# A change to a kernel

A Trainium2 kernel in Tile. Each change is traced through the code before it is run; then its result is given, and at the end why.

## The inputs

From the reference program:

~~~python
D_MODEL = 1024
BATCH = 1
SEQ = 1024
DEPTH = 1
HEAD_DIM = 64
D_A = D_MODEL // 4
D_B = 3 * D_MODEL // 8
D_C = 3 * D_MODEL // 8
D_MIX = D_A + D_B + D_C
N_HEADS_A = D_A // HEAD_DIM
N_BLOCKS_B = D_B // HEAD_DIM
N_HEADS_C = D_C // HEAD_DIM
CHUNK = 128
CONV_B = 4
LRU_C = 8.0
LORA_W = 64
LORA_A = 64
LORA_G = 128
D_FF = 2816
CONV_FF = 3
N_MOD = 6
EPS = 1e-6
LN_EPS = 1e-5
GN_EPS = 64e-5
P_A = 2 * D_A
P_B = 2 * D_B
P_C = 3 * D_C + LORA_W + LORA_A + LORA_G
P_IN = P_A + P_B + P_C
kernel_name = "hybrid_sgu_rglru_rwkv7_adaln"
_first_inputs = setup_inputs
_narrow_inputs = setup_inputs
~~~

The reference program's inputs, by name, type and shape:

~~~text
x: float32 [1, 1024, 1024]
c: float32 [1, 1024]
w_mod: float32 [1, 1024, 6144]
b_mod: float32 [1, 6144]
norm_mix: float32 [1, 1024]
w_in: float32 [1, 1024, 2688]
w_out: float32 [1, 1024, 1024]
sgu_ln_g: float32 [1, 256]
sgu_ln_b: float32 [1, 256]
sgu_w: float32 [1, 4, 128, 128]
sgu_b: float32 [1, 4, 128]
lru_conv_w: float32 [1, 4, 384]
lru_conv_b: float32 [1, 384]
lru_w_a: float32 [1, 6, 64, 64]
lru_b_a: float32 [1, 384]
lru_w_x: float32 [1, 6, 64, 64]
lru_b_x: float32 [1, 384]
lru_lambda: float32 [1, 384]
rwkv_mu: float32 [1, 1408]
rwkv_w0: float32 [1, 384]
rwkv_w2: float32 [1, 64, 384]
rwkv_a0: float32 [1, 384]
rwkv_a2: float32 [1, 64, 384]
rwkv_g2: float32 [1, 128, 384]
rwkv_k_k: float32 [1, 384]
rwkv_k_a: float32 [1, 384]
rwkv_r_k: float32 [1, 6, 64]
rwkv_ln_w: float32 [1, 384]
rwkv_ln_b: float32 [1, 384]
norm_ffn: float32 [1, 1024]
ffn_w_up: float32 [1, 1024, 5632]
ffn_conv_w: float32 [1, 3, 2816]
ffn_conv_b: float32 [1, 2816]
ffn_w_down: float32 [1, 2816, 1024]
norm_final: float32 [1024]
~~~

## The kernel

This version passes the check below. Parts that the changes do not touch are left out, as marked.

~~~python
import math
from contextlib import ExitStack
import numpy as np
import concourse.bass as bass
import concourse.tile as tile
from concourse import mybir
from concourse._compat import with_exitstack
F32 = mybir.dt.float32
F32R = mybir.dt.float32r
I32 = mybir.dt.int32
AF = mybir.ActivationFunctionType
ALU = mybir.AluOpType
PSUM = bass.MemoryType.PSUM
DRAM = bass.MemoryType.DRAM
P = 128
D = 1024
S = 1024
H = 512
KT = D // P
# ... lines 20 to 26 left out
_PCOLS = [
    ("c", 8), ("b_mod", 48), ("norm_mix", 8), ("norm_ffn", 8), ("norm_final", 8),
    ("lru_conv_w", 12), ("lru_conv_b", 3), ("lru_b_a", 3), ("lru_b_x", 3), ("lru_lambda", 3),
    ("rwkv_mu", 11), ("rwkv_w0", 3), ("rwkv_a0", 3), ("rwkv_k_k", 3), ("rwkv_k_a", 3),
    ("rwkv_r_k", 3), ("rwkv_ln_w", 3), ("rwkv_ln_b", 3),
    ("ffn_conv_w", 66), ("ffn_conv_b", 22),
]
_POFF = {}
_o = 0
for _n, _w in _PCOLS:
# ... lines 37 to 56 stand in the diff
            SY.dma_start(dbg[name], ap)
    pr = cp.tile([P, NPAR], F32, name="pr")
    SY.dma_start(pr, par)
    cst = cp.tile([P, NCONST], F32, name="cst")
    SY.dma_start(cst, const)
    def col(name, i=0, n=1):
        return pr[:, _POFF[name] + i: _POFF[name] + i + n]
    ident = cst[:, C_ID:C_ID + P]
    m64 = cst[:, C_M64:C_M64 + P]
# ... lines 66 to 79 stand in the diff
    hw0 = cp.tile([P, 3], F32, name="hw0")
# ... lines 81 to 86 stand in the diff
    V.tensor_scalar(oka, hka, -1.0, 1.0, ALU.mult, ALU.add)
    cryC = cp.tile([P, 11], F32, name="cryC")
    cryB = cp.tile([P, 9], F32, name="cryB")
    hlast = cp.tile([P, 3], F32, name="hlast")
    SS = cp.tile([P, 3, 64], F32, name="SS")
    sp4 = cp.tile([P, 3], F32, name="sp4")
    sp8 = cp.tile([P, 3], F32, name="sp8")
    spt = cp.tile([P, 12], F32, name="spt")
    e_, s_, s2_, a_ = spt[:, 0:3], spt[:, 3:6], spt[:, 6:9], spt[:, 9:12]
    lam = col("lru_lambda", 0, 3)
    A.activation(e_, lam, AF.Abs)
    A.activation(e_, e_, AF.Exp, scale=-1.0)
# ... lines 99 to 111 left out
    def rsqrt(v, n, nm):
# ... lines 113 to 116 left out
        V.tensor_scalar(yi, yi, -1.0, float(0x5F3759DF), ALU.mult, ALU.add)
        V.tensor_scalar(h, v, -0.5, None, ALU.mult)
        for _ in range(3):
            V.tensor_tensor(u, y, y, ALU.mult)
            V.tensor_tensor(u, u, h, ALU.mult)
            V.scalar_tensor_tensor(y, u, 1.5, y, ALU.add, ALU.mult)
        return y
    def split(src, hi, lo, eng=None):
        A.copy(hi, src)
        (eng or V).tensor_tensor(lo, src, hi.bitcast(F32), ALU.subtract)
# ... lines 127 to 135 stand in the diff
                lo[:, :n].rearrange("p (k c) -> p k c", c=c))
    def gemm(ps, w, acts):
        hi, lo = w
        for k, (ah, al) in enumerate(acts):
# ... lines 140 to 149 stand in the diff
        rb = pool.tile([P, H], F32, tag=tag, name=f"rb_{nm}", bufs=bufs)
        pb = psp.tile([P, H], F32, tag="m", name=f"pb_{nm}")
        for j in range(4):
            T.matmul(pb[:, j * P:(j + 1) * P], r[:, j:j + 1].broadcast_to([P, P]), ident, start=True, stop=True)
# ... lines 154 to 160 stand in the diff
    chp = p1.enter_context(tc.tile_pool(name="chp", bufs=1, space=PSUM))
    yd = drp.tile([KT, P, S], F32, name="yd")
# ... lines 163 to 207 stand in the diff
    g2s = r2.tile([P, 384], F32, name="g2s")
    SY.dma_start(g2s, g2w)
    lrw = r2.tile([P, 768], F32, name="lrw")
    SY.dma_start(lrw, lruw.rearrange("p a b c -> p (a b c)"))
    lrw = lrw.rearrange("p (a b c) -> p a b c", a=3, b=2)
    swT = r2.tile([P, 512], F32, name="swT")
    SY.dma_start(swT, sgu_wT.rearrange("p a b -> p (a b)"))
    for hh in range(4):
        G.tensor_tensor(swT[:, hh * P:(hh + 1) * P], swT[:, hh * P:(hh + 1) * P], m128, ALU.mult)
    sln = r2.tile([P, 512], F32, name="sln")
    SY.dma_start(sln, sgu_ln.partition_broadcast(P))
# ... lines 219 to 224 stand in the diff
        return r2.tile([P, H], F32, tag="tb", name=nm, bufs=NTB)
    def yout(kt, f, src):
        SY.dma_start(yd[kt, :, f * H:f * H + H], src)
    def c_tile(f, wi, idx, o, nm):
        wt = load_w(w_in[wi], f"{nm}{f}", WENG)
        ps = acp.tile([P, H], F32, tag="acc", name=f"pc_{nm}{f}")
        gemm(ps, wt, acts[f])
        mu = col("rwkv_mu", idx)
        A.activation(o, ps, AF.Copy, scale=omu[:, idx:idx + 1])
        V.scalar_tensor_tensor(o[:, 1:H], ps[:, 0:H - 1], mu, o[:, 1:H], ALU.mult, ALU.add)
        if f == 0:
            A.copy(cryC[:, idx:idx + 1], ps[:, H - 1:H])
        else:
            V.scalar_tensor_tensor(o[:, 0:1], cryC[:, idx:idx + 1], mu, o[:, 0:1], ALU.mult, ALU.add)
        return o
    def ch(t):
        return t.rearrange("p (c t) -> p c t", t=64)
    def rwkv(j, f, xwa, sgg):
# ... lines 243 to 250 stand in the diff
        bv = r1.tile([P, H], F32, tag="bv", name=f"bv{n}")
        gc = r1.tile([P, 8], F32, tag="gc", name=f"gc{n}", bufs=3)
        k = c_tile(f, 2 + 3 * j, 3 + j, t2(f"k{n}"), f"k{j}")
        ps = mp.tile([P, H], F32, tag="m", name=f"pw{n}")
        T.matmul(ps, lor[0:64, jc], xwa[0:64], start=True, stop=True)
        sg = t2(f"sg{n}")
        A.activation(sg, ps, AF.Tanh, scale=0.5, bias=hw0[:, j:j + 1])
        G.tensor_scalar(sg, sg, 0.5, 0.5, ALU.mult, ALU.add)
        cc = t2(f"cc{n}")
        V.tensor_tensor_scan(cc, scanm, sg, 0.0, ALU.mult, ALU.add)
        ps = mp.tile([P, H], F32, tag="m", name=f"pa{n}")
        T.matmul(ps, lor[64:128, jc], xwa[64:128], start=True, stop=True)
        a = t2(f"a{n}")
        A.activation(a, ps, AF.Tanh, scale=0.5, bias=ha0[:, j:j + 1])
# ... lines 265 to 268 left out
        A.activation(cc, cc, AF.Exp, scale=KAP)
        kk = t2(f"kk{n}")
        A.activation(kk, k, AF.Square, scale=col("rwkv_k_k", j))
        ps = mp.tile([P, H], F32, tag="m", name=f"pn{n}")
# ... lines 273 to 277 left out
        ps = mp.tile([P, H], F32, tag="m", name=f"pnb{n}")
# ... lines 279 to 283 left out
        A.activation(sg, a, AF.Identity, scale=hka[:, j:j + 1], bias=oka[:, j:j + 1])
        G.tensor_tensor(k, k, sg, ALU.mult)
        KB = r2.tile([P, 8, 2, 64], F32, tag="KB", name=f"KB{n}", bufs=2)
        V.scalar_tensor_tensor(a, a, 1.0, cc, ALU.add, ALU.mult)
        V.scalar_tensor_tensor(KB[:, :, 0, :], ch(a), 0.5, ch(kk), ALU.mult, ALU.mult)
        G.tensor_tensor(KB[:, :, 1, :], ch(k), ch(cc), ALU.mult)
        def to_kg(src, o, t0):
            for g in range(2):
                for hh in range(2):
                    r_ = slice(64 * hh, 64 * hh + 64)
                    (V if hh == 0 else G).tensor_tensor(
                        KG[g][r_, hh, :, o:o + 64], ch(src)[r_, 4 * g:4 * g + 4, :],
                        gm[r_, 4 * g:4 * g + 4, t0:t0 + 64], ALU.mult)
# ... lines 297 to 306 stand in the diff
                o_ = slice(64 - 64 * hh, 128 - 64 * hh)
                ps = mp.tile([P, 4, P], F32, tag="m", name=f"pg{n}{g}{hh}")
# ... lines 309 to 328 stand in the diff
                T.transpose(ps[:, c, :], KB[:, 4 * g + c, :, :].rearrange("p a b -> p (a b)"), ident)
            A.copy(KBt[g][:, 0, :, :], ps[:, :, 0:64])
            A.copy(KBt[g][0:64, 1, :, :], ps[64:128, :, 64:128])
            A.copy(KBt[g][64:128, 1, :, :], ps[0:64, :, 64:128])
        v = c_tile(f, 4 + 3 * j, 6 + j, t2(f"v{n}"), f"v{j}")
        ps = mp.tile([P, 4, 2, 64], F32, tag="m", name=f"pv{n}")
        for i in range(4):
            T.transpose(ps[:, i, :, :].rearrange("p a b -> p (a b)"), v[:, i * P:(i + 1) * P], ident)
        for g in range(2):
            for par_ in range(2):
                for hh in range(2):
# ... lines 340 to 389 stand in the diff
                    G.memset(W[0][r_, hh, 0, :], 0.0)
                else:
                    G.tensor_copy(W[0][r_, hh, 0, :], SS[r_, j, :])
            for c in range(8):
                g, ci = c // 4, c % 4
# ... lines 395 to 412 stand in the diff
                    for hh in range(2):
                        r_ = slice(64 * hh, 64 * hh + 64)
                        T.matmul(Q[hh][r_, 128:192], KBt[g][:, hh, ci, :], W[g][:, hh, ci, :], start=False, stop=True,
                                 skip_group_check=True)
# ... lines 417 to 426 stand in the diff
                    A.copy(oc[:, hh, :], Q[hh][64:128, 0:64])
        def finish():
            bs = r1.tile([P, 8, 6], F32, tag="bs", name=f"bs{n}")
            mv = r1.tile([P, 8, 2], F32, tag="mv", name=f"mv{n}")
            Ov = O.rearrange("p a (h v) -> p (a h) v", v=64)
            for i in range(8):
                V.bn_stats(bs[:, i, :], Ov[:, i, :])
                V.bn_aggr(mv[:, i, :], bs[:, i, :])
            rs = r1.tile([P, 8], F32, tag="rsg", name=f"rsg{n}")
# ... lines 436 to 442 stand in the diff
            o = r2.tile([P, H], F32, tag="o", name=f"o{n}", bufs=1)
            A.activation(o, ps, AF.Identity, scale=col("rwkv_ln_w", j), bias=col("rwkv_ln_b", j))
            V.tensor_tensor(o, o, bv, ALU.add)
            ps = mp.tile([P, H], F32, tag="m", name=f"pgt{n}")
            T.matmul(ps, g2s[:, jc], sgg, start=True, stop=True)
            V.tensor_tensor(o, o, ps, ALU.mult)
            yout(5 + j, f, o)
            tap(f"yc{j}{f}", o)
        return lanes, chain, finish
    def lru(i, f):
        n = f"{i}{f}"
        wt = load_w(w_in[11 + 2 * i], f"xr{n}", WENG)
        taps = [col("lru_conv_w", 3 * q + i) for q in range(4)]
        ps = acp.tile([P, H], F32, tag="acc", name=f"pb{n}")
        gemm(ps, wt, acts[f])
        o = tb(f"xr{n}")
        A.activation(o, ps, AF.Identity, scale=taps[3], bias=col("lru_conv_b", i))
        for d in range(1, 4):
            V.scalar_tensor_tensor(o[:, d:H], ps[:, 0:H - d], taps[3 - d], o[:, d:H], ALU.mult, ALU.add)
            if f:
                V.scalar_tensor_tensor(o[:, 0:d], cryB[:, 3 * i + 3 - d:3 * i + 3], taps[3 - d], o[:, 0:d],
# ... lines 464 to 497 stand in the diff
        bs = r2.tile([P, 4, 6], F32, tag="sbs", name=f"sbs{f}")
        mv = r2.tile([P, 4, 2], F32, tag="smv", name=f"smv{f}")
        for n in range(4):
            ps = acp.tile([P, H], F32, tag="acc", name=f"pav{f}{n}")
            ns = slice(n * P, (n + 1) * P)
            for k in range(KT):
                ah, al = acts[f][k]
                hi, lo = wv[k // 4][0][:, k % 4, :], wv[k // 4][1][:, k % 4, :]
                T.matmul(ps[:, 0:256], ah[:, ns], hi, start=(k == 0), stop=False)
                T.matmul(ps[:, 0:256], ah[:, ns], lo, start=False, stop=False)
# ... lines 508 to 514 left out
        rs = r2.tile([P, 4], F32, tag="srs", name=f"srs{f}")
        V.tensor_scalar(rs.unsqueeze(2), mv[:, :, 1:2], LN_EPS, None, ALU.add)
        rs = rsqrt(rs, 4, f"a{f}")
# ... lines 518 to 524 left out
        for i in range(2):
            wt = load_w(w_in[17 + i], f"u{i}{f}", WENG)
            ps = acp.tile([P, H], F32, tag="acc", name=f"pu{i}{f}")
# ... lines 528 to 530 left out
            ps = mp.tile([P, H], F32, tag="m", name=f"pmx{i}{f}")
            for n in range(4):
                z = zs[n // 2][:, (n % 2) * 256:(n % 2) * 256 + 256]
                for hh in range(2):
                    hd = 2 * i + hh
                    T.matmul(ps[64 * hh:64 * hh + 64, n * P:(n + 1) * P], z[:, hd * 64:hd * 64 + 64],
                             swT[:, hd * P:(hd + 1) * P], start=True, stop=True)
            o = tb(f"ya{i}{f}")
            V.tensor_tensor(o.rearrange("p (n t) -> p n t", t=P), ps.rearrange("p (n t) -> p n t", t=P),
# ... lines 540 to 590 stand in the diff
        rp.close()
        p1.close()
        return
    tap("mod", modc)
    if stop == "mix":
        r2s.close()
        rp.close()
        p1.close()
        return
    r2s.close()
    f1 = ctx.enter_context(tc.tile_pool(name="f1", bufs=1, reuse_waits="tile"))
# ... lines 602 to 616 stand in the diff
        for k in range(KT):
            x = f1.tile([P, H], F32, tag="x1", name=f"x1_{f}{k}", bufs=16)
            SY.dma_start(x, xT[k * P:(k + 1) * P, fs])
            x1[f][k] = x
            wt = load_w(w_out[k], f"wo{f}{k}")
            ps = acp.tile([P, H], F32, tag="acc", name=f"po{f}{k}")
            gemm(ps, wt, ya)
            V.scalar_tensor_tensor(x, ps, modc[:, 16 + k:17 + k], x, ALU.mult, ALU.add)
            sq = f2(f"sq2{f}{k}")
            A.activation(sq, x, AF.Square)
            if k == 0:
                G.tensor_copy(acc, sq)
# ... lines 629 to 645 stand in the diff
            p1.close()
            fa2 = ctx.enter_context(tc.tile_pool(name="fa2", bufs=1, side="right", reuse_waits="tile"))
    def ffn_up(ft):
        out = [tuple(fa2.tile([P, H], F32R, tag="ac", name=f"ac{ft}{f}{p}", bufs=24) for p in "hl") for f in range(2)]
        wg = load_w(w_up[ft], f"ug{ft}")
        carry = f1.tile([P, 2], F32, tag="cryf", name=f"cf{ft}", bufs=2)
        taps = [col("ffn_conv_w", 22 * n + ft) for n in range(3)]
        gs = []
        for f in range(2):
            ps = acp.tile([P, H], F32, tag="acc", name=f"pg{ft}{f}")
# ... lines 656 to 668 left out
            ps = acp.tile([P, H], F32, tag="acc", name=f"pv{ft}{f}")
# ... lines 670 to 674 left out
        ps = acp.tile([P, H], F32, tag="acc", name=f"pd{b}{k}{f}")
        gemm(ps, wd, [t[f] for t in blk])
# ... lines 677 to 679 left out
    for b, (g0, g1) in enumerate(FBLK):
# ... lines 681 to 686 left out
        blk = [fa.pop(ft) for ft in range(g0, g1)]
        if not last:
            for k in range(KT):
                wd = load_w(w_down[k][:, g0:g1, :], f"wd{b}{k}")
                for f in range(2):
                    down(b, k, f, blk, wd)
    for f in range(2):
        acc = f1.tile([P, H], F32, tag="sacc", name=f"sa3{f}", bufs=2)
        for k in range(KT):
            wd = load_w(w_down[k][:, g0:g1, :], f"wd{b}{f}{k}")
            down(b, k, f, blk, wd)
            sq = f2(f"sq3{f}{k}")
            A.activation(sq, x1[f][k], AF.Square)
            if k == 0:
# ... lines 701 to 707 stand in the diff
            SY.dma_start(outT[k * P:(k + 1) * P, f * H:f * H + H], o)
# ... lines 709 to 720 stand in the diff
    for j in range(3):
        order += [c + 3 + j, c + j, c + 6 + j]
    for j in range(3):
        order += [4 + j, 7 + j]
    order += [0, 1]
    a["w_in"] = np.stack([t[n] for n in order])
    a["w_v"] = i["w_in"][0][:, 256:512].reshape(2, 4, P, 256).transpose(0, 2, 1, 3)
    a["w_out"] = _tiles(i["w_out"][0], 8)
    a["w_up"] = _tiles(i["ffn_w_up"][0], 44)
# ... lines 730 to 736 stand in the diff
    cst[:, C_ID:C_ID + P] = np.eye(P)
    s64 = r[:, None] % 64
    t64 = np.arange(64)[None]
    cst[:, C_M64:C_M64 + 64] = s64 < t64
    cst[:, C_M64 + 64:C_M64 + P] = s64 <= t64
    cst[:, C_M128:C_M128 + P] = r[:, None] <= r[None]
# ... lines 743 to 754 stand in the diff
    a["lora"] = np.concatenate([i["rwkv_w2"][0], i["rwkv_a2"][0]], axis=0)
    a["g2w"] = i["rwkv_g2"][0]
    lw = np.zeros((P, 3, 2, P), np.float32)
    for m, n in enumerate(("lru_w_a", "lru_w_x")):
        for b in range(6):
            o = 64 * (b % 2)
# ... lines 761 to 767 stand in the diff
    from concourse.bass_utils import run_bass_kernel_spmd as _run
    nc = _bacc.Bacc("TRN2", target_bir_lowering=False, num_devices=1)
    host = layout({k: np.asarray(v) for k, v in inputs.items()})
    arrays, args = {}, []
    for name in _ORDER:
        a = host[name]
        arrays[f"in_{name}_dram"] = a
        args.append(nc.dram_tensor(f"in_{name}_dram", a.shape, mybir.dt.from_np(a.dtype), kind="ExternalInput").ap())
    args.append(nc.dram_tensor("out_0_dram", (D, S), F32, kind="ExternalOutput").ap())
# ... lines 777 to 780 left out
~~~

## The check

Each version is built for the chip and then run in the instruction-level simulator with its race detector on. The run must end, and the outputs must be finite and agree with the reference within bounds. A version can fail by a data race, a semaphore race, a deadlock, NaN or inf, wrong values, a read of memory that it has not written, or a refusal by the build. The simulator fills memory that was never written with NaN and refuses most reads of bytes that still belong to an earlier tile. Tile gives a tile its slot at its first write; tiles of one tag take their slots in the order in which the code first writes them, while other ready work may be reordered; a deadlock over slots is found when the kernel is built. The race detector takes semaphore waits and drains, with what follows from them, as order. Queue order serves between TensorE's matmuls and transposes, except in the row-tile case below; on another engine it does not order a compute instruction's write after an earlier compute instruction's read, whatever the distance. It also counts as data races, when nothing orders them, two engines on one PSUM bank and 32-partition quadrant, reads included; two matmuls from different row tiles of one tiling mode into one bank and quadrant; and two Pool instructions in which different Q7 cores both read or both write the same 16 partitions, the cores being counted from each operand's start partition. A wait on an engine's compute instruction covers its earlier compute instructions. Most reads of SBUF or PSUM bytes last written under another tensor's name are refused, padding included.

## Change 1, to the kernel above

~~~diff
--- before.py
+++ after.py
@@ -37,20 +37,21 @@
     _POFF[_n] = _o
     _o += _w
 NPAR = _o
-C_ID, C_M64, C_M128, C_BONE, C_HSEL, C_SCAN = 0, 128, 256, 384, 512, 514
-NCONST = 514 + 512
+C_ID, C_M64, C_M128, C_BONE, C_HSEL, C_HM, C_SCAN, C_EYE = 0, 128, 256, 384, 512, 514, 515, 1027
+NCONST = 1027 + 128
 FBLK = [(0, 5), (5, 10), (10, 14), (14, 18), (18, 22)]
-NT2, NTB, NF2 = 11, 6, 7
+NT2, NTB, NF2 = 10, 9, 7
+NWR, NWL, NH = 3, 2, 18
 WENG = None
 @with_exitstack
 def trunk(ctx: ExitStack, tc: tile.TileContext, xT, wmod, w_in, w_v, w_out, w_up, w_down,
-          par, const, eye, sgu_ln, sgu_wT, sgu_b, lora, g2w, lruw, outT, dbg=None):
+          par, const, sgu_ln, sgu_wT, sgu_b, lora, g2w, lruw, outT, dbg=None):
     nc = tc.nc
     dbg = dbg or {}
     V, A, G, T, SY = nc.vector, nc.scalar, nc.gpsimd, nc.tensor, nc.sync
     cp = ctx.enter_context(tc.tile_pool(name="cp", bufs=1))
     wp = ctx.enter_context(tc.tile_pool(name="wp", bufs=2))
-    hp = ctx.enter_context(tc.tile_pool(name="hp", bufs=18))
+    hp = ctx.enter_context(tc.tile_pool(name="hp", bufs=NH))
     drp = ctx.enter_context(tc.tile_pool(name="dr", bufs=1, space=DRAM))
     def tap(name, ap):
         if name in dbg:
@@ -66,14 +67,17 @@
     m128 = cst[:, C_M128:C_M128 + P]
     bone = cst[:, C_BONE:C_BONE + P]
     hsel = cst[:, C_HSEL:C_HSEL + 2]
+    hm16 = cst[:, C_HM:C_HM + 1]
     scanm = cst[:, C_SCAN:C_SCAN + H]
+    ey = cst[:, C_EYE:C_EYE + P]
     ones = cp.tile([P, 1], F32, name="ones")
     G.memset(ones, 1.0)
     modc = cp.tile([P, 48], F32, name="modc")
     sg1 = cp.tile([P, 8], F32, name="sg1")
     sg2 = cp.tile([P, 8], F32, name="sg2")
     cs = cp.tile([P, 8], F32, name="cs")
-    A.activation(cs, col("c", 0, 8), AF.Sigmoid)
+    A.activation(cs, col("c", 0, 8), AF.Tanh, scale=0.5)
+    V.tensor_scalar(cs, cs, 0.5, 0.5, ALU.mult, ALU.add)
     V.tensor_tensor(cs, cs, col("c", 0, 8), ALU.mult)
     omu = cp.tile([P, 11], F32, name="omu")
     V.tensor_scalar(omu, col("rwkv_mu", 0, 11), -1.0, 1.0, ALU.mult, ALU.add)
@@ -81,6 +85,8 @@
     V.tensor_scalar(hw0, col("rwkv_w0", 0, 3), 0.5, None, ALU.mult)
     ha0 = cp.tile([P, 3], F32, name="ha0")
     V.tensor_scalar(ha0, col("rwkv_a0", 0, 3), 0.5, None, ALU.mult)
+    hbx = cp.tile([P, 3], F32, name="hbx")
+    V.tensor_scalar(hbx, col("lru_b_x", 0, 3), 0.5, None, ALU.mult)
     hka = cp.tile([P, 3], F32, name="hka")
     V.tensor_scalar(hka, col("rwkv_k_a", 0, 3), 0.5, None, ALU.mult)
     oka = cp.tile([P, 3], F32, name="oka")
@@ -127,9 +133,9 @@
     def load_w(src, nm, eng=None):
         k, c = src.shape[-2:]
         n = k * c
-        raw = wp.tile([P, 1024], F32, tag="wraw", name=f"wr_{nm}", bufs=3)
-        hi = wp.tile([P, 1024], F32R, tag="whi", name=f"wh_{nm}")
-        lo = wp.tile([P, 1024], F32R, tag="wlo", name=f"wl_{nm}")
+        raw = wp.tile([P, 1024], F32, tag="wraw", name=f"wr_{nm}", bufs=NWR)
+        lo = wp.tile([P, 1024], F32R, tag="wlo", name=f"wl_{nm}", bufs=NWL)
+        hi = wp.tile([P, 1024], F32R, tag="whi", name=f"wh_{nm}", bufs=NWL)
         SY.dma_start(raw[:, :n], src.rearrange("p k c -> p (k c)"))
         split(raw[:, :n], hi[:, :n], lo[:, :n], eng)
         return (hi[:, :n].rearrange("p (k c) -> p k c", c=c),
@@ -140,10 +146,12 @@
             T.matmul(ps, hi[:, k, :], ah, start=(k == 0), stop=False)
             T.matmul(ps, hi[:, k, :], al, start=False, stop=False)
             T.matmul(ps, lo[:, k, :], ah, start=False, stop=(k == len(acts) - 1))
-    def rstd_bcast(acc, psp, pool, tag, nm, bufs):
+    def sumsq_bcast(acc, psp, pool, tag, nm, bufs):
         pss = psp.tile([P, H], F32, tag="m", name=f"pss_{nm}")
         for j in range(4):
             T.matmul(pss[:, j:j + 1], acc[:, j * P:(j + 1) * P], ones, start=True, stop=True)
+        return rstd_bcast(pss, psp, pool, tag, nm, bufs)
+    def rstd_bcast(pss, psp, pool, tag, nm, bufs):
         v = cp.tile([P, 4], F32, tag="rsv", name=f"rsv_{nm}", bufs=2)
         V.tensor_scalar(v, pss[:, 0:4], 1.0 / D, EPS, ALU.mult, ALU.add)
         r = rsqrt(v, 4, nm)
@@ -154,7 +162,26 @@
         A.copy(rb, pb)
         return rb
     def htile(nm):
-        return (hp.tile([P, H], F32R, tag="h", name=f"{nm}h"), hp.tile([P, H], F32R, tag="h", name=f"{nm}l"))
+        return tuple(hp.tile([P, H], F32R, tag="h", name=f"{nm}{p}") for p in "hl")
+    def mod_block(m, pool, wtile, bufs, psp, ap=False):
+        acc = pool.tile([P, H], F32, tag="macc", name=f"macc{m}", bufs=bufs)
+        for k2 in range(KT // 2):
+            wt = wtile(f"wm{m}_{k2}")
+            SY.dma_start(wt, wmod[m, k2])
+            for j in range(2):
+                k = 2 * k2 + j
+                if ap:
+                    A.activation(acc if k == 0 else wt[:, j, :], wt[:, j, :], AF.Copy, scale=cs[:, k:k + 1])
+                    if k:
+                        G.tensor_tensor(acc, acc, wt[:, j, :], ALU.add)
+                elif k == 0:
+                    V.tensor_scalar(acc, wt[:, j, :], cs[:, k:k + 1], None, ALU.mult)
+                else:
+                    V.scalar_tensor_tensor(acc, wt[:, j, :], cs[:, k:k + 1], acc, ALU.mult, ALU.add)
+        ps = psp.tile([P, H], F32, tag="m", name=f"pm{m}")
+        for i in range(4):
+            T.matmul(ps[:, i:i + 1], acc[:, i * P:(i + 1) * P], ones, start=True, stop=True)
+        V.tensor_tensor(modc[:, 4 * m:4 * m + 4], ps[:, 0:4], col("b_mod", 4 * m, 4), ALU.add)
     acp = ctx.enter_context(tc.tile_pool(name="acc", bufs=3, space=PSUM))
     mp = ctx.enter_context(tc.tile_pool(name="mp", bufs=3, space=PSUM))
     p1 = ExitStack()
@@ -163,45 +190,33 @@
     rp = ExitStack()
     r1 = rp.enter_context(tc.tile_pool(name="r1", bufs=2, side="right", reuse_waits="tile"))
     r2s = ExitStack()
-    def sumsq(f, xs, pool, eng):
-        acc = pool.tile([P, H], F32, tag="sacc", name=f"sa{f}", bufs=1)
-        for k in range(KT):
-            x = xs(k)
-            sq = x if f else pool.tile([P, H], F32, tag="sq", name=f"sqx{f}{k}", bufs=2)
-            A.activation(sq, x, AF.Square)
-            if k == 0:
-                eng.tensor_copy(acc, sq)
-            else:
-                eng.tensor_tensor(acc, acc, sq, ALU.add)
-        return acc
-    def h_tile(f, k, x, rb, eng):
-        eng.tensor_tensor(x, x, rb, ALU.mult)
-        A.activation(x, x, AF.Identity, scale=sg1[:, k:k + 1], bias=modc[:, k:k + 1])
-        hi, lo = htile(f"h{f}{k}")
-        split(x, hi, lo)
-        if k == 0:
-            tap(f"h0{f}", x)
-        return hi, lo
+    def h_tile(f, k, x, rb, hl):
+        hi, lo = hl
+        sh = modc[:, 2 * k:2 * k + 1]
+        V.scalar_tensor_tensor(x, x, sg1[:, k:k + 1], rb, ALU.mult, ALU.mult)
+        A.activation(hi, x, AF.Identity, bias=sh)
+        V.scalar_tensor_tensor(lo, x, sh, hi.bitcast(F32), ALU.add, ALU.subtract)
+        return hl
     acts = [[], []]
     with tc.tile_pool(name="st", bufs=1, reuse_waits="tile") as st:
         xs = []
+        pss = mp.tile([P, H], F32, tag="m", name="pss_n10")
         for k in range(KT):
             xk = st.tile([P, H], F32, tag=f"x{k}", name=f"x0{k}")
             SY.dma_start(xk, xT[k * P:(k + 1) * P, 0:H])
+            sq = st.tile([P, H], F32, tag="sq", name=f"sqx{k}", bufs=3)
+            A.activation(sq, xk, AF.Square)
+            for j in range(4):
+                T.matmul(pss[:, j:j + 1], sq[:, j * P:(j + 1) * P], ones, start=(k == 0 and j == 0),
+                         stop=(k == KT - 1), skip_group_check=True)
             xs.append(xk)
-        acc = sumsq(0, lambda k: xs[k], st, V)
-        rb = rstd_bcast(acc, mp, st, "rb", "n10", 1)
-        for k in range(KT):
-            pm = mp.tile([P, H], F32, tag="m", name=f"pm{k}")
-            for i in range(2):
-                wt = st.tile([P, 1024], F32, tag="wm", name=f"wm{k}_{i}", bufs=8)
-                SY.dma_start(wt, wmod[2 * k + i].rearrange("p k c -> p (k c)"))
-                for j in range(KT):
-                    T.matmul(pm[:, i:i + 1], wt[:, j * P:(j + 1) * P], cs[:, j:j + 1],
-                             start=(j == 0), stop=(j == KT - 1))
-                V.tensor_tensor(modc[:, 8 * i + k:8 * i + k + 1], pm[:, i:i + 1], col("b_mod", 8 * i + k), ALU.add)
-            V.scalar_tensor_tensor(sg1[:, k:k + 1], modc[:, 8 + k:9 + k], 1.0, col("norm_mix", k), ALU.add, ALU.mult)
-            acts[0].append(h_tile(0, k, xs[k], rb, V))
+        rb = rstd_bcast(pss, mp, st, "rb", "n10", 1)
+        for m in range(4):
+            mod_block(m, st, lambda nm: st.tile([P, 2, H], F32, tag="wm", name=nm, bufs=6), 2, mp, m == 2)
+            for k in range(2 * m, 2 * m + 2):
+                V.scalar_tensor_tensor(sg1[:, k:k + 1], modc[:, 2 * k + 1:2 * k + 2], 1.0, col("norm_mix", k),
+                                       ALU.add, ALU.mult)
+                acts[0].append(h_tile(0, k, xs[k], rb, htile(f"h0{k}")))
     r2 = r2s.enter_context(tc.tile_pool(name="r2", bufs=1, reuse_waits="tile"))
     lor = r2.tile([P, 384], F32, name="lor")
     SY.dma_start(lor, lora)
@@ -219,6 +234,9 @@
     sbb = r2.tile([P, 2, P], F32, name="sbb")
     for hh in range(4):
         SY.dma_start(sbb[64 * (hh % 2):64 * (hh % 2) + 64, hh // 2, :], sgu_b[hh].partition_broadcast(64))
+    bonr = r2.tile([P, 3, P], F32, name="bonr")
+    for j in range(3):
+        G.tensor_scalar(bonr[:, j, :], bone, col("rwkv_r_k", j), None, ALU.mult)
     def t2(nm):
         return r2.tile([P, H], F32, tag="t2", name=nm, bufs=NT2)
     def tb(nm):
@@ -243,8 +261,7 @@
         jc = slice(j * P, (j + 1) * P)
         n = f"{j}{f}"
         KG = [r1.tile([P, 2, 4, P], F32, tag="KG", name=f"KG{n}{g}", bufs=4) for g in range(2)]
-        AR = [r1.tile([P, 4, 64], F32, tag="AR", name=f"AR{n}{g}", bufs=4) for g in range(2)]
-        AK = r1.tile([P, 8, 64], F32, tag="AK", name=f"AK{n}")
+        AK = r1.tile([P, 8, P], F32, tag="AK", name=f"AK{n}")
         KBt = [r1.tile([P, 2, 4, 64], F32, tag="KBt", name=f"KBt{n}{g}", bufs=4) for g in range(2)]
         W = [r1.tile([P, 2, 4, 64], F32, tag="W", name=f"W{n}{g}", bufs=4) for g in range(2)]
         O = r1.tile([P, 4, P], F32, tag="O", name=f"O{n}")
@@ -297,10 +314,7 @@
         to_kg(kk, 0, 0)
         r = c_tile(f, 3 + 3 * j, j, t2(f"r{n}"), f"r{j}")
         to_kg(r, 64, 1)
-        G.tensor_scalar(r, r, col("rwkv_r_k", j), None, ALU.mult)
         G.tensor_tensor(k, r, k, ALU.mult)
-        for hh in range(2):
-            G.memset(AK[64 * hh + 32:64 * hh + 64, :, 0:32], 0.0)
         for g in range(2):
             for hh in range(2):
                 r_ = slice(64 * hh, 64 * hh + 64)
@@ -309,20 +323,13 @@
                 for c in range(4):
                     T.matmul(ps[:, c, :], KB[r_, 4 * g + c, :, :].rearrange("p a b -> p (a b)"),
                              KG[g][r_, hh, c, :], start=True, stop=True)
-                b0 = 64 * hh
-                A.copy(AK[b0:b0 + 32, 4 * g:4 * g + 4, :], ps[0:32, :, 0:64])
-                A.copy(AK[b0 + 32:b0 + 64, 4 * g:4 * g + 4, 32:64], ps[32:64, :, 32:64])
-                V.tensor_tensor(AR[g][r_, :, :], ps[0:64, :, 64:128],
-                                m64[0:64, 64:128].unsqueeze(1).broadcast_to([64, 4, 64]), ALU.mult)
+                V.tensor_tensor(AK[r_, 4 * g:4 * g + 4, :], ps[0:64, :, :],
+                                m64[0:64, :].unsqueeze(1).broadcast_to([64, 4, P]), ALU.mult)
                 V.tensor_tensor(KG[g][o_, hh, :, :], ps[64:128, :, :],
                                 m64[64:128, :].unsqueeze(1).broadcast_to([64, 4, P]), ALU.mult)
-        dA = drp.tile([32, 1024], F32, tag="dA", name=f"dA{n}", bufs=2)
-        dN = drp.tile([32, 1024], F32, tag="dN", name=f"dN{n}", bufs=2)
+        dA = drp.tile([8, 2, 4160], F32, tag="dA", name=f"dA{n}", bufs=3)
         for hh in range(2):
-            for bb in range(2):
-                u0 = (hh * 2 + bb) * 8
-                SY.dma_start(dA[u0:u0 + 8, :].rearrange("c (s t) -> s c t", t=32),
-                             AK[64 * hh + 32 * bb:64 * hh + 32 * bb + 32, :, 32 * bb:32 * bb + 32])
+            SY.dma_start(dA[:, hh, 0:4096].rearrange("c (s t) -> s c t", t=64), AK[64 * hh:64 * hh + 64, :, 0:64])
         for g in range(2):
             ps = mp.tile([P, 4, P], F32, tag="m", name=f"pt{n}{g}")
             for c in range(4):
@@ -340,50 +347,66 @@
                     A.copy(W[g][64 - 64 * hh:128 - 64 * hh, hh, par_:4:2, :],
                            ps[64 * par_:64 * par_ + 64, 2 * g:2 * g + 2, hh, :])
         ps = mp.tile([P, H], F32, tag="m", name=f"pbn{n}")
-        T.matmul(ps, bone, k, start=True, stop=True)
+        T.matmul(ps, bonr[:, j, :], k, start=True, stop=True)
         V.tensor_tensor(bv, v, ps, ALU.mult)
-        mod_rest(3)
         def lanes():
-            LA = r2.tile([P, 32, 32], F32, tag="LA", name=f"LA{n}")
-            LX = r2.tile([P, 8, 32], F32, tag="LX", name=f"LX{n}")
-            LT = r2.tile([P, 256], F32, tag="LT", name=f"LT{n}")
-            for qq in range(4):
-                SY.dma_start(LA[32 * qq:32 * qq + 32].rearrange("p a b -> p (a b)"), dA)
-            SY.dma_start(LX.rearrange("p a b -> p (a b)"), eye)
-            for i in range(31):
-                m, w = i // 4 + 1, 31 - i
+            LA = r2.tile([P, 16, 16], F32, tag="LA", name=f"LA{n}", bufs=2)
+            LX = r2.tile([P, 8, 16], F32, tag="LX", name=f"LX{n}", bufs=2)
+            LT = r2.tile([P, 128], F32, tag="LT", name=f"LT{n}", bufs=2)
+            blk = dA.rearrange("c h (b x) -> (c h b) x", x=1040)[:, 0:1024].rearrange("u (s t) -> u s t", t=64)
+            for qq in range(2):
+                SY.dma_start(LA[64 * qq:64 * qq + 64], blk[:, 0:16, 0:16])
+            G.tensor_copy(LX.rearrange("p a b -> p (a b)"), ey)
+            for i in range(15):
+                m, w = i // 2 + 1, 15 - i
                 tmp = LT[:, 0:m * w].rearrange("p (a b) -> p a b", b=w)
                 V.tensor_tensor(tmp, LX[:, 0:m, i:i + 1].broadcast_to([P, m, w]),
-                                LA[:, i:i + 1, i + 1:32].broadcast_to([P, m, w]), ALU.mult)
-                V.tensor_tensor(LX[:, 0:m, i + 1:32], LX[:, 0:m, i + 1:32], tmp, ALU.subtract)
+                                LA[:, i:i + 1, i + 1:16].broadcast_to([P, m, w]), ALU.mult)
+                V.tensor_tensor(LX[:, 0:m, i + 1:16], LX[:, 0:m, i + 1:16], tmp, ALU.subtract)
             V.tensor_scalar(LX, LX, -1.0, None, ALU.mult)
-            for qq in range(4):
-                SY.dma_start(dN.rearrange("u (m q i) -> u m q i", q=4, i=32)[:, :, qq, :], LX[32 * qq:32 * qq + 32])
+            for qq in range(2):
+                SY.dma_start(blk[:, qq:16:2, 0:16], LX[64 * qq:64 * qq + 64])
+            for hh in range(2):
+                SY.dma_start(AK[64 * hh:64 * hh + 64, :, 0:64],
+                             dA[:, hh, 0:4096].rearrange("c (s t) -> s c t", t=64))
         def chain():
             X1 = r2.tile([P, 8, 32], F32, tag="X1", name=f"X1{n}")
+            Z = r2.tile([P, 8, 32], F32, tag="Z", name=f"Z{n}")
+            for q in range(4):
+                b0, c0 = 32 * q, 32 * (q % 2)
+                V.transpose(X1[b0:b0 + 32, :, :], AK[b0:b0 + 32, :, c0:c0 + 32])
+            ps = mp.tile([P, 8, 64], F32, tag="m", name=f"pz{n}")
+            for c in range(8):
+                for q in range(4):
+                    b0, c0 = 32 * q, 32 * (q % 2)
+                    T.matmul(ps[b0:b0 + 32, c, 0:16], AK[b0:b0 + 16, c, c0:c0 + 32], X1[b0:b0 + 16, c, 0:16],
+                             start=True, stop=True, tile_position=(b0, b0))
+            A.activation(Z[:, :, 0:16], ps[:, :, 0:16], AF.Copy, scale=hm16)
+            for c in range(8):
+                for q in range(4):
+                    b0, c0 = 32 * q, 32 * (q % 2)
+                    T.matmul(ps[b0:b0 + 16, c, 16:32], Z[b0:b0 + 32, c, 0:16], AK[b0:b0 + 32, c, c0 + 16:c0 + 32],
+                             start=True, stop=True, tile_position=(b0, b0))
+            for q in range(4):
+                b0, c0 = 32 * q, 32 * (q % 2)
+                A.copy(AK[b0:b0 + 16, :, c0 + 16:c0 + 32], ps[b0:b0 + 16, :, 16:32])
             for hh in range(2):
-                for bb in range(2):
-                    u0 = (hh * 2 + bb) * 8
-                    SY.dma_start(AK[64 * hh + 32 * bb:64 * hh + 32 * bb + 32, :, 32 * bb:32 * bb + 32],
-                                 dN[u0:u0 + 8, :].rearrange("c (s t) -> s c t", t=32))
                 V.transpose(X1[64 * hh:64 * hh + 32, :, :], AK[64 * hh:64 * hh + 32, :, 0:32])
-            ps = mp.tile([P, 8, 32], F32, tag="m", name=f"pz{n}")
-            Z = r2.tile([P, 8, 32], F32, tag="Z", name=f"Z{n}")
+            ps = mp.tile([P, 8, 64], F32, tag="m", name=f"py{n}")
             for c in range(8):
                 for hh in range(2):
                     b0 = 64 * hh
-                    T.matmul(ps[b0 + 32:b0 + 64, c, :], AK[b0:b0 + 32, c, 32:64], X1[b0:b0 + 32, c, :],
+                    T.matmul(ps[b0 + 32:b0 + 64, c, 0:32], AK[b0:b0 + 32, c, 32:64], X1[b0:b0 + 32, c, :],
                              start=True, stop=True)
-            A.copy(Z[32:64], ps[32:64])
-            A.copy(Z[96:128], ps[96:128])
-            ps = mp.tile([P, 8, 32], F32, tag="m", name=f"py{n}")
+            A.copy(Z[32:64], ps[32:64, :, 0:32])
+            A.copy(Z[96:128], ps[96:128, :, 0:32])
             for c in range(8):
                 for hh in range(2):
                     b0 = 64 * hh
-                    T.matmul(ps[b0:b0 + 32, c, :], Z[b0 + 32:b0 + 64, c, :], AK[b0 + 32:b0 + 64, c, 32:64],
+                    T.matmul(ps[b0:b0 + 32, c, 32:64], Z[b0 + 32:b0 + 64, c, :], AK[b0 + 32:b0 + 64, c, 32:64],
                              start=True, stop=True)
-            A.copy(AK[0:32, :, 32:64], ps[0:32])
-            A.copy(AK[64:96, :, 32:64], ps[64:96])
+            A.copy(AK[0:32, :, 32:64], ps[0:32, :, 32:64])
+            A.copy(AK[64:96, :, 32:64], ps[64:96, :, 32:64])
             for hh in range(2):
                 r_ = slice(64 * hh, 64 * hh + 64)
                 if f == 0:
@@ -395,18 +418,18 @@
                 Q = [chp.tile([P, H], F32, tag=f"q{hh}", name=f"q{hh}_{n}{c}") for hh in range(2)]
                 Y = r1.tile([P, 64], F32, tag="Y", name=f"Y{n}{c}")
                 lastc = f == 1 and c == 7
+                for hh in range(2):
+                    T.matmul(Q[hh][:, 0:64], KG[g][:, hh, ci, :], W[g][:, hh, ci, :], start=True, stop=True)
                 if not lastc:
-                    SG = r1.tile([P, 64], F32, tag="SG", name=f"SG{n}{c}")
                     for hh in range(2):
                         r_ = slice(64 * hh, 64 * hh + 64)
-                        G.tensor_scalar(SG[r_], W[g][r_, hh, ci, :], gc[r_, c:c + 1], None, ALU.mult)
-                for hh in range(2):
-                    T.matmul(Q[hh][:, 0:64], KG[g][:, hh, ci, :], W[g][:, hh, ci, :], start=True, stop=True)
+                        T.matmul(Q[hh][r_, 128:192], ident[r_, r_], W[g][r_, hh, ci, :], start=False, stop=True,
+                                 skip_group_check=True)
                 V.tensor_copy(Y[0:64], Q[0][0:64, 0:64])
                 A.copy(Y[64:128], Q[1][0:64, 0:64])
                 for hh in range(2):
                     r_ = slice(64 * hh, 64 * hh + 64)
-                    T.matmul(Q[hh][r_, 64:128], AK[r_, c, :], Y[r_], start=False, stop=True, skip_group_check=True)
+                    T.matmul(Q[hh][r_, 64:128], AK[r_, c, 0:64], Y[r_], start=False, stop=True, skip_group_check=True)
                 V.tensor_copy(W[g][0:64, 0, ci, :], Q[0][0:64, 64:128])
                 A.copy(W[g][64:128, 1, ci, :], Q[1][64:128, 64:128])
                 if not lastc:
@@ -417,10 +440,13 @@
                     for hh in range(2):
                         r_ = slice(64 * hh, 64 * hh + 64)
                         dst = SS[r_, j, :] if c == 7 else W[(c + 1) // 4][r_, hh, (c + 1) % 4, :]
-                        V.scalar_tensor_tensor(dst, Q[hh][r_, 128:192], gc[r_, c:c + 1], SG[r_], ALU.mult, ALU.add)
+                        if hh == 0:
+                            V.tensor_scalar(dst, Q[hh][r_, 128:192], gc[r_, c:c + 1], None, ALU.mult)
+                        else:
+                            A.activation(dst, Q[hh][r_, 128:192], AF.Copy, scale=gc[r_, c:c + 1])
                 for hh in range(2):
                     r_ = slice(64 * hh, 64 * hh + 64)
-                    T.matmul(Q[hh][64:128, 0:64], AR[g][r_, ci, :], W[g][r_, hh, ci, :], start=False, stop=True,
+                    T.matmul(Q[hh][64:128, 0:64], AK[r_, c, 64:128], W[g][r_, hh, ci, :], start=False, stop=True,
                              skip_group_check=True)
                 oc = O[64 * (c % 2):64 * (c % 2) + 64, c // 2, :].rearrange("p (a b) -> p a b", b=64)
                 for hh in range(2):
@@ -436,7 +462,7 @@
             V.tensor_scalar(rs.unsqueeze(2), mv[:, :, 1:2], GN_EPS, None, ALU.add)
             rs = rsqrt(rs, 8, f"o{n}")
             for i in range(8):
-                G.tensor_scalar(Ov[:, i, :], Ov[:, i, :], mv[:, i, 0:1], rs[:, i:i + 1], ALU.subtract, ALU.mult)
+                V.tensor_scalar(Ov[:, i, :], Ov[:, i, :], mv[:, i, 0:1], rs[:, i:i + 1], ALU.subtract, ALU.mult)
             ps = mp.tile([P, H], F32, tag="m", name=f"po{n}")
             for i in range(4):
                 T.transpose(ps[:, i * P:(i + 1) * P], O[:, i, :], ident)
@@ -464,34 +490,38 @@
                                        ALU.mult, ALU.add)
         if f == 0:
             A.copy(cryB[:, 3 * i:3 * i + 3], ps[:, H - 3:H])
-        ps = mp.tile([P, H], F32, tag="m", name=f"pra{n}")
-        T.matmul(ps, lrw[:, i, 0, :], o, start=True, stop=True)
         r = tb(f"rg{n}")
-        A.activation(r, ps, AF.Sigmoid, bias=col("lru_b_a", i))
-        ps = mp.tile([P, H], F32, tag="m", name=f"pix{n}")
-        T.matmul(ps, lrw[:, i, 1, :], o, start=True, stop=True)
         ig = tb(f"ig{n}")
-        A.activation(ig, ps, AF.Sigmoid, bias=col("lru_b_x", i))
-        G.tensor_tensor(o, ig, o, ALU.mult)
-        A.activation(ig, r, AF.Exp, scale=sp8[:, i:i + 1])
-        A.activation(r, r, AF.Tanh, scale=sp4[:, i:i + 1])
-        V.scalar_tensor_tensor(r, ig, 1.0, r, ALU.add, ALU.mult)
-        V.scalar_tensor_tensor(ig, r, 2.0, r, ALU.subtract, ALU.mult)
-        A.activation(ig, ig, AF.Sqrt, scale=-1.0)
-        A.activation(r, r, AF.Identity, scale=-1.0, bias=1.0)
-        G.tensor_tensor(ig, ig, o, ALU.mult)
-        V.tensor_tensor_scan(o, r, ig, 0.0 if f == 0 else hlast[:, i:i + 1], ALU.mult, ALU.add)
-        if f == 0:
-            G.tensor_copy(hlast[:, i:i + 1], o[:, H - 1:H])
-        wt = load_w(w_in[12 + 2 * i], f"yg{n}", WENG)
-        ps = acp.tile([P, H], F32, tag="acc", name=f"pyg{n}")
-        gemm(ps, wt, acts[f])
-        yg = tb(f"yg{n}")
-        A.activation(yg, ps, AF.Gelu_apprx_tanh)
-        G.tensor_tensor(o, o, yg, ALU.mult)
-        yout(2 + i, f, o)
-        mod_rest(2)
-        tap(f"yb{n}", o)
+        def gates():
+            ps = mp.tile([P, H], F32, tag="m", name=f"pra{n}")
+            T.matmul(ps, lrw[:, i, 0, :], o, start=True, stop=True)
+            A.activation(r, ps, AF.Sigmoid, bias=col("lru_b_a", i))
+            ps = mp.tile([P, H], F32, tag="m", name=f"pix{n}")
+            T.matmul(ps, lrw[:, i, 1, :], o, start=True, stop=True)
+            A.activation(ig, ps, AF.Tanh, scale=0.5, bias=hbx[:, i:i + 1])
+            V.scalar_tensor_tensor(o, ig, 1.0, o, ALU.add, ALU.mult)
+        def decay():
+            A.activation(ig, r, AF.Exp, scale=sp8[:, i:i + 1])
+            A.activation(r, r, AF.Tanh, scale=sp4[:, i:i + 1])
+            V.scalar_tensor_tensor(r, ig, 1.0, r, ALU.add, ALU.mult)
+            V.scalar_tensor_tensor(ig, r, 2.0, r, ALU.subtract, ALU.mult)
+        def scan():
+            A.activation(ig, ig, AF.Sqrt, scale=-0.25)
+            A.activation(r, r, AF.Identity, scale=-1.0, bias=1.0)
+            G.tensor_tensor(ig, ig, o, ALU.mult)
+            V.tensor_tensor_scan(o, r, ig, 0.0 if f == 0 else hlast[:, i:i + 1], ALU.mult, ALU.add)
+            if f == 0:
+                G.tensor_copy(hlast[:, i:i + 1], o[:, H - 1:H])
+        def gate():
+            wt = load_w(w_in[12 + 2 * i], f"yg{n}", WENG)
+            ps = acp.tile([P, H], F32, tag="acc", name=f"pyg{n}")
+            gemm(ps, wt, acts[f])
+            yg = tb(f"yg{n}")
+            A.activation(yg, ps, AF.Gelu_apprx_tanh)
+            G.tensor_tensor(o, o, yg, ALU.mult)
+            yout(2 + i, f, o)
+            tap(f"yb{n}", o)
+        return gates, decay, scan, gate
     def sgu(f):
         wv = [load_w(w_v[0], f"v0{f}", WENG), load_w(w_v[1], f"v1{f}", WENG)]
         zs = []
@@ -540,51 +570,57 @@
                             sbb[:, i:i + 1, :].broadcast_to([P, 4, P]), ALU.add)
             G.tensor_tensor(o, o, u, ALU.mult)
             yout(i, f, o)
-            if f == 0:
-                mod_rest(1)
             tap(f"ya{i}{f}", o)
-    modq = list(range(16, 48))
+    modq = list(range(4, 12))
     def mod_rest(n):
         for _ in range(n):
-            m = modq.pop(0)
-            wt = wp.tile([P, 1024], F32, tag="wraw", name=f"wm{m}", bufs=3)
-            SY.dma_start(wt, wmod[m].rearrange("p k c -> p (k c)"))
-            ps = mp.tile([P, H], F32, tag="m", name=f"pm{m}")
-            for j in range(KT):
-                T.matmul(ps[:, 0:1], wt[:, j * P:(j + 1) * P], cs[:, j:j + 1], start=(j == 0), stop=(j == KT - 1))
-            V.tensor_tensor(modc[:, m:m + 1], ps[:, 0:1], col("b_mod", m), ALU.add)
+            mod_block(modq.pop(0), r2, lambda nm: wp.tile([P, 2, H], F32, tag="wraw", name=nm, bufs=NWR), 1, mp)
     stop = dbg.get("stop")
     for f in range(2):
         if f == 1:
-            def xload(k, t):
-                x = r2.tile([P, H], F32, tag="ld", name=f"x1{t}{k}", bufs=3)
+            for k in range(KT):
+                x = tb(f"x1{k}")
                 SY.dma_start(x, xT[k * P:(k + 1) * P, H:S])
-                return x
-            acc = sumsq(1, lambda k: xload(k, "a"), r2, G)
-            rb = rstd_bcast(acc, mp, r2, "rb", "n11", 1)
-            for k in range(KT):
-                acts[1].append(h_tile(1, k, xload(k, "b"), rb, G))
+                acts[1].append(h_tile(1, k, x, rb1, htile(f"h1{k}")))
         xwa = r2.tile([P, H], F32, tag="xwa", name=f"xwa{f}", bufs=1)
         c_tile(f, 0, 9, xwa, "xwa")
         A.activation(xwa[0:64], xwa[0:64], AF.Tanh)
         sgg = r2.tile([P, H], F32, tag="sgg", name=f"sgg{f}", bufs=2)
         c_tile(f, 1, 10, sgg, "xg")
-        A.activation(sgg, sgg, AF.Sigmoid)
+        A.activation(sgg, sgg, AF.Tanh, scale=0.5)
+        G.tensor_scalar(sgg, sgg, 0.5, 0.5, ALU.mult, ALU.add)
         L0, M0, E0 = rwkv(0, f, xwa, sgg)
         L0()
+        if f == 0:
+            acc = r2.tile([P, H], F32, name="sacc")
+            for k in range(KT):
+                x = tb(f"xs1{k}")
+                SY.dma_start(x, xT[k * P:(k + 1) * P, H:S])
+                A.activation(acc if k == 0 else x, x, AF.Square)
+                if k:
+                    G.tensor_tensor(acc, acc, x, ALU.add)
+            rb1 = sumsq_bcast(acc, mp, r2, "rb", "n11", 1)
         L1, M1, E1 = rwkv(1, f, xwa, sgg)
         M0()
         L1()
+        b0 = lru(0, f)
         L2, M2, E2 = rwkv(2, f, xwa, sgg)
         E0()
         M1()
         L2()
-        lru(0, f)
+        mod_rest(2)
+        b1 = lru(1, f)
+        b2 = lru(2, f)
+        for st_ in range(3):
+            for b in (b0, b1, b2):
+                b[st_]()
         E1()
-        lru(1, f)
         M2()
-        lru(2, f)
+        for b in (b0, b1, b2):
+            b[3]()
+        mod_rest(1)
         sgu(f)
+        mod_rest(1)
         E2()
     if stop == "c0":
         r2s.close()
@@ -602,15 +638,19 @@
     V.scalar_tensor_tensor(sg2, modc[:, 32:40], 1.0, col("norm_ffn", 0, 8), ALU.add, ALU.mult)
     def f2(nm):
         return f1.tile([P, H], F32, tag="f2", name=nm, bufs=NF2)
+    def pair(f, nm):
+        if f == 0:
+            return htile(nm)
+        return tuple(f1.tile([P, H], F32R, tag="h2", name=f"{nm}{p}", bufs=16) for p in "hl")
     x1 = [[None] * KT, [None] * KT]
     acts2 = [[], []]
     for f in range(2):
         fs = slice(f * H, f * H + H)
         ya = []
         for k in range(KT):
+            hi, lo = pair(f, f"y{f}{k}")
             yr = f2(f"yr{f}{k}")
             SY.dma_start(yr, yd[k, :, fs])
-            hi, lo = htile(f"y{f}{k}")
             split(yr, hi, lo)
             ya.append((hi, lo))
         acc = f1.tile([P, H], F32, tag="sacc", name=f"sa2{f}", bufs=2)
@@ -629,17 +669,14 @@
             else:
                 V.tensor_tensor(acc, acc, sq, ALU.add)
             tap(f"x1_{f}{k}", x)
-        rb = rstd_bcast(acc, mp, f1, "rb", f"n2{f}", 2)
+        rb = sumsq_bcast(acc, mp, f1, "rb", f"n2{f}", 2)
         for k in range(KT):
             hn = f2(f"hn{f}{k}")
-            V.tensor_tensor(hn, x1[f][k], rb, ALU.mult)
-            A.activation(hn, hn, AF.Identity, scale=sg2[:, k:k + 1], bias=modc[:, 24 + k:25 + k])
-            if f == 0:
-                hi = f1.tile([P, H], F32R, tag="h2", name=f"g{k}h", bufs=16)
-                lo = f1.tile([P, H], F32R, tag="h2", name=f"g{k}l", bufs=16)
-            else:
-                hi, lo = htile(f"g1{k}")
-            split(hn, hi, lo)
+            sh = modc[:, 24 + k:25 + k]
+            V.scalar_tensor_tensor(hn, x1[f][k], sg2[:, k:k + 1], rb, ALU.mult, ALU.mult)
+            hi, lo = pair(f, f"g{f}{k}")
+            A.activation(hi, hn, AF.Identity, bias=sh)
+            V.scalar_tensor_tensor(lo, hn, sh, hi.bitcast(F32), ALU.add, ALU.subtract)
             acts2[f].append((hi, lo))
         if f == 0:
             rp.close()
@@ -701,7 +738,7 @@
                 V.tensor_copy(acc, sq)
             else:
                 V.tensor_tensor(acc, acc, sq, ALU.add)
-        rb = rstd_bcast(acc, mp, f1, "rb", f"n3{f}", 2)
+        rb = sumsq_bcast(acc, mp, f1, "rb", f"n3{f}", 2)
         for k in range(KT):
             o = f2(f"of{f}{k}")
             V.scalar_tensor_tensor(o, x1[f][k], col("norm_final", k), rb, ALU.mult, ALU.mult)
@@ -709,12 +746,15 @@
 def _tiles(w, n):
     k = w.shape[0] // P
     return np.ascontiguousarray(w.reshape(k, P, n, P).transpose(2, 1, 0, 3))
+def _mod_order(w):
+    w = w.reshape(-1, 48, P)
+    order = [(n % 2) * 8 + n // 2 for n in range(16)] + list(range(16, 48))
+    return w[:, order].reshape(-1, 48 * P)
 def layout(i):
     a = {}
     a["xT"] = i["x"][0].T
     wm = i["w_mod"][0]
-    t = _tiles(wm, 48)
-    a["wmod"] = np.concatenate([t[0:16].reshape(2, 8, P, 8, P).swapaxes(0, 1).reshape(16, P, 8, P), t[16:]])
+    a["wmod"] = _mod_order(wm).reshape(4, 2, P, 12, H).transpose(3, 0, 2, 1, 4)
     t = _tiles(i["w_in"][0], 21)
     c = 10
     order = [c + 9, c + 10]
@@ -730,7 +770,8 @@
     a["w_down"] = _tiles(i["ffn_w_down"][0], 8)
     cols = []
     for n, w in _PCOLS:
-        cols.append(np.asarray(i[n]).reshape(w, P).T)
+        v = np.asarray(i[n])
+        cols.append((_mod_order(v) if n == "b_mod" else v).reshape(w, P).T)
     a["par"] = np.concatenate(cols, axis=1)
     cst = np.zeros((P, NCONST), np.float32)
     r = np.arange(P)
@@ -743,12 +784,13 @@
     cst[:, C_BONE:C_BONE + P] = (r[:, None] // 64) == (r[None] // 64)
     cst[:, C_HSEL:C_HSEL + 2] = (r[:, None] // 64) == np.arange(2)[None]
     cst[:, C_SCAN:C_SCAN + H] = (np.arange(H) % 64 != 0)[None]
+    cst[:, C_HM] = r % 32 >= 16
+    e = np.zeros((2, 64, 8, 16), np.float32)
+    for q in range(2):
+        for m in range(8):
+            e[q, :, m, 2 * m + q] = 1.0
+    cst[:, C_EYE:C_EYE + P] = e.reshape(P, P)
     a["const"] = cst
-    e = np.zeros((4, 32, 8, 32), np.float32)
-    for q in range(4):
-        for m in range(8):
-            e[q, :, m, 4 * m + q] = 1.0
-    a["eye"] = e.reshape(P, 256)
     a["sgu_ln"] = np.concatenate([i["sgu_ln_g"][0], i["sgu_ln_b"][0]])
     a["sgu_wT"] = i["sgu_w"][0].transpose(2, 0, 1)
     a["sgu_b"] = i["sgu_b"][0]
@@ -761,7 +803,7 @@
             lw[o:o + 64, b // 2, m, o:o + 64] = i[n][0][b]
     a["lruw"] = lw
     return {k: np.ascontiguousarray(v) for k, v in a.items()}
-_ORDER = ["xT", "wmod", "w_in", "w_v", "w_out", "w_up", "w_down", "par", "const", "eye",
+_ORDER = ["xT", "wmod", "w_in", "w_v", "w_out", "w_up", "w_down", "par", "const",
           "sgu_ln", "sgu_wT", "sgu_b", "lora", "g2w", "lruw"]
 def kernel(**inputs):
     import concourse.bacc as _bacc
~~~

### Trace

1. Hunks in order.
- Constants: `C_HM`=514, `C_SCAN`=515, `C_EYE`=1027, `NCONST`=1155. `NT2` goes 11 to 10 and `NTB` 6 to 9. The `eye` input goes.
- `cs` uses Tanh; `hbx` is new.
- `load_w` reorders its tiles.
- `rstd_bcast` is split; `htile` is rewritten; `mod_block` (tag `macc`) is new.
- `st` phase: `pss_n10` accumulates in PSUM; `h_tile` is fused.
- `bonr` is new.
- `rwkv`: `AR` merges into `AK` [P,8,128]; the `r` scaling and the AK memsets go; `dA` is [8,2,4160]; `dN` goes.
- `lanes` uses 16-blocks. `chain` adds a 16-to-32 merge with `tile_position`, and an identity matmul replaces `SG`.
- `finish` moves to V; `lru` becomes four stages; the main loop is reordered.
- The ffn prologue uses `pair`; host layout changes.

2. Constants and host: 1027+128=1155, and `e` reshapes to [128,128]. `order[2k]=k` and `order[2k+1]=8+k`, so `modc[:, 2k]` is shift and 2k+1 is scale. `h_tile` and `sg1` read them that way. `b_mod` gets the same order. `wmod[m,k2]` is [P,2,H] with row 128(2·k2+j)+p, matching `cs[:, k]`. Blocks 0–3 run in `st`; `modq` holds 8, and 2+1+1 per half pops all 8.

3. `pss_n10`: only k=0, j=0 has `start`. The Trainium skill's PSUM page says such a matmul clears the bits of the whole bank over the quadrants written, so j=1..3 at k=0 overwrite and k=1..7 add. All are K=128. Correct.

4. Are the DRAM blocks right? Block b starts at 1040b = 64·16b+16b, the diagonal. For b=3, the last row ends at 3120+960+16=4096, inside what `dA[:, hh, 0:4096]` wrote; the padding is not read. Row s=2m+qq on write-back agrees with `ey`. In the elimination the largest m·w is 4·9=36 (i=6), under 128.

5. Merge: X1[s,t]=AK[t,s], so the first product is (N11·A12) transposed in rows 16–31, and `hm16` zeroes rows 0–15. The second product gives N11·A12·N22, the right sign for N=−inverse. Row tile b0 writes quadrant b0 only, for b0=0, 32, 64, 96. In `py`, rows 0/64 go to quadrants 1/3 and rows 32/96 to 0/2. No quadrant has two row tiles. Z columns 0:16 are written for all partitions before being read.

6. Identity matmul: the KG matmul with `start=True` clears the bank; columns 128:192 are overwritten by `ident[r_, r_]`, and KBt then adds. Q[0] sees only row tile 0 among half-height matmuls, Q[1] only row tile 64. `gc*(state+update)` equals the old formula. W is read before `V.tensor_copy(W[g][0:64, 0, ci, :], ...)`, a tracked write after read.

7. Slots: tag `tb` holds xr, rg, ig for three i: 9 of 9. `yg` needs a tenth, but rg and ig end in `scan`, before `gate`, and slots come from a free pool. `xs1` and `x1` tiles are transient. In tag `h`, y0 (16) releases after `po0`, then g0 follows; h2 does the same for y1 and g1. No cycle.

8. Space, by difference in r2: LA −2048, t2 −2048, tb +6144, `ld` −6144, macc +2048, bonr +1536, giving −512. r1: AK +4096, AR −4096, SG −512. cp grows by about 640. No growth overall.

9. Removed Pool work: `G.tensor_scalar(r, r, col("rwkv_r_k", j), ...)`. It wrote `r` after `to_kg(r, 64, 1)` had read it on Pool, so Tile had to emit a Pool wait on those reads. The next line, `G.tensor_tensor(k, r, k, ALU.mult)`, came after that wait. What orders it now?

10. `to_kg` with hh=1 runs on G and reads `ch(src)[r_, ...]`, r_=64:128. Counted from start partition 64, cores 0–3 read r's partitions 64–127, once per g. `G.tensor_tensor(k, r, k)` starts at 0, so cores 4–7 read the same bytes. These are two Pool instructions with different cores reading the same partitions, which the check counts as a race unless ordered.

11. Candidate waits. RAW on `r` names A and V, which both readers need equally. The write of `k` follows Pool's own read in `G.tensor_tensor(KB[:, :, 1, :], ch(k), ch(cc), ...)`, but that precedes `to_kg(r)`, and a wait covers only an instruction and what is before it. The RAW on `k` from `k*sg` is earlier still. Outputs differ: KG against k. A pair of SBUF reads is no RAW, WAR or WAW, so no data dependency is recorded. The Trainium skill's GPSIMD page also says consecutive Pool instructions are no barrier between cores. Unlike step 9's old code, nothing printed closes this; it recurs in all six `rwkv` calls.

12. Other new Pool work: `bonr`, the `LX` copy, `macc` adds, `sgg` and `xs1` adds all start at partition 0. The value changes in lru, (tanh+1)·x with sqrt scale −0.25, cancel correctly. `bonr` carries r_k in the contraction rows, so the unscaled `r` gives the same sum.

13. Weighing: values, slots and PSUM order hold. The merge's `tile_position` matmuls are the next riskiest and close on disjoint quadrants. The fault met first is the pair of unordered Pool reads of `r` in the first `rwkv(0, 0)`, left by the removed in-place scaling. It depends on the detector judging reads as stated and on no incidental Pool wait. The forecast is a data race.

Verdict before the run: it fails with a data race (chance of passing: 36 in 100).

### Result

The version passed the check.

## Why change 1 passed

A near version was refused by the build:

~~~text
ValueError: Not enough space for pool "f1" with 86.0625 kb per partition, max_allocated=0 in MemoryType.SB. There was 83.09375 kb per partition left
  Pool allocated at kernel.py:638
  line 820, in kernel: trunk(tc, *args)
~~~

From that version to this one (the hunks that bear on the fault; 4 others are left out):

~~~diff
--- before.py
+++ after.py
@@ -42,5 +42,5 @@
 FBLK = [(0, 5), (5, 10), (10, 14), (14, 18), (18, 22)]
 NT2, NTB, NF2 = 10, 9, 7
-NWL, NWH, NH = 5, 2, 20
+NWR, NWL, NH = 3, 2, 18
 WENG = None
 @with_exitstack
@@ -134,7 +134,7 @@
         k, c = src.shape[-2:]
         n = k * c
+        raw = wp.tile([P, 1024], F32, tag="wraw", name=f"wr_{nm}", bufs=NWR)
         lo = wp.tile([P, 1024], F32R, tag="wlo", name=f"wl_{nm}", bufs=NWL)
-        hi = wp.tile([P, 1024], F32R, tag="whi", name=f"wh_{nm}", bufs=NWH)
-        raw = lo.bitcast(F32)
+        hi = wp.tile([P, 1024], F32R, tag="whi", name=f"wh_{nm}", bufs=NWL)
         SY.dma_start(raw[:, :n], src.rearrange("p k c -> p (k c)"))
         split(raw[:, :n], hi[:, :n], lo[:, :n], eng)
~~~

The tight place is SBUF space when `f1` opens. `r2s` is closed by then, but `cp`, `wp`, `hp` and `r1` still hold space.

Per partition, `f1` needs `x1` 32 KiB, `h2` 32, `f2` 14, `sacc` 4, `rb` 4, and `cryf` 0.0625 after padding. The sum is 86.0625, exactly the message's figure, and this version needs the same.

The near version had `NWL, NWH, NH = 5, 2, 20`. That gives `wp` 20+8 = 28 KiB and `hp` 40, and the message says 83.09375 was left. This version has `NWR, NWL, NH = 3, 2, 18`. Its `wp` is 12+8+8 = 28 KiB, unchanged in total, and its `hp` is 36. The two fewer `h` slots, one pair, free 4 KiB, so about 87.09 is left and the margin is about 1.03 KiB. The rule that all open pools must fit comes from the message; the 2 KiB slot size comes from the code.

With 18 slots `f == 0` still works. The eight y pairs take 16 slots, and `sumsq_bcast` needs every `po` product first, so they can be released before the g pairs. For `f == 1`, `pair` uses `h2`.

The trace in hindsight. Steps 9 to 11 went wrong as a forecast. From `G.tensor_tensor(k, r, k, ALU.mult)` having no dependency on the `to_kg` reads of `r`, they took it that no order existed on the built schedule. Tile may add waits between the two, which step 13 conceded but weighed too lightly. The core counting itself is sound. Which wait ordered the pair is not printed, and the pass does not clear the chip.

Step 8 stopped at "No growth overall" and never reached `f1`, the pool that decided the near version. Comparing with the kernel before would have nearly closed it: `wp` 28 KiB, `hp` 36 and `f1` 86.0625 on both sides, `r1` down 512 bytes. Its "about 640" for `cp` is too high: the constants grow 512 bytes after padding and `hbx` takes 32, so 544. Its total also counts the saving in `r2`, which is closed when `f1` opens; there `cp` and `r1` together grow by 32 bytes, small against the margin of about 1.03 KiB.

To carry over. When a change moves buffer counts between pools, total the pools open together at the tightest opening, counting bytes per slot, and compare with the passing version. A missing dependency between two Pool reads does not by itself show that no order exists on the built schedule.
